# A change to a kernel

A Trainium2 kernel in raw Bass. Each change is traced through the code before it is run; then its result is given, and at the end why.

## The inputs

From the reference program:

~~~python
D_MODEL = 1024
BATCH = 1
SEQ = 256
DEPTH = 1
GRID_W = 64
CTX_LEN = 256
N_BRANCH = 3
BRANCH_WIDTH = D_MODEL // 2
POOL_WINDOWS = (2, 4, 8, 16)
POOL_GROUPS = len(POOL_WINDOWS)
POOL_GROUP_DIM = BRANCH_WIDTH // POOL_GROUPS
DIFF_HEAD_DIM = 64
DIFF_HEADS = BRANCH_WIDTH // (2 * DIFF_HEAD_DIM)
DIFF_V_DIM = 2 * DIFF_HEAD_DIM
DIFF_QK_WIDTH = DIFF_HEADS * 2 * DIFF_HEAD_DIM
DIFF_V_WIDTH = DIFF_HEADS * DIFF_V_DIM
ROPE_AXIS_FREQS = DIFF_HEAD_DIM // 4
ROPE_THETA = 10000.0
Q_BLOCK = 128
RWKV_HEAD = 64
RWKV_HEADS = BRANCH_WIDTH // RWKV_HEAD
RWKV_WIDTH = RWKV_HEADS * RWKV_HEAD
DECAY_LORA = 64
AAA_LORA = 64
GATE_LORA = 128
RWKV_SPLITS = (RWKV_WIDTH, RWKV_WIDTH, RWKV_WIDTH, 2 * DECAY_LORA, 2 * AAA_LORA, GATE_LORA)
RWKV_IN = 3 * RWKV_WIDTH + 2 * DECAY_LORA + 2 * AAA_LORA + GATE_LORA
IN_SPLITS = (BRANCH_WIDTH, DIFF_QK_WIDTH, DIFF_QK_WIDTH, DIFF_V_WIDTH, RWKV_IN, N_BRANCH * D_MODEL)
N_GROUPS = 4
EXPERTS_PER_GROUP = 8
TOP_K = 2
N_MOD = 6
def setup_inputs(seed=0):
    out = dict(first_inputs(seed))
    for name, value in second_inputs(seed + 1).items():
        if name != "x":
            out[name + "_2"] = value
    return out
def setup_inputs(seed=0):
    import zlib
    import numpy as np
    out = dict(_drawn_inputs(seed))
    spreads = {}
    factors = {'norm1_g': 2.801,
     'pool_scale': 2.903,
     'q_norm_g': 6.383,
     'k_norm_g': 5.819,
     'lambda_qk': 8.0,
     'subln_g': 4.424,
     'decay_w2': 4.473,
     'aaa_a2': 3.102,
     'k_k': 3.183,
     'gn_w': 6.814,
     'gn_b': 7.977,
     'mla_q_norm_2': 8.0,
     'mla_kv_norm_2': 8.0,
     'na_rel_bias_2': 28.394,
     'swa_sinks_2': 56.404}
    for name, (base, spread) in spreads.items():
        noise = np.random.default_rng([zlib.crc32(name.encode()), seed]).standard_normal(out[name].shape)
        drawn = base * np.exp(spread * noise) if base else spread * noise
        out[name] = jnp.asarray(drawn.astype(out[name].dtype))
    for name, factor in factors.items():
        out[name] = (out[name] * factor).astype(out[name].dtype)
    return out
~~~

## The kernel

This version passes the check below. Parts that the changes do not touch are left out, as marked.

~~~python
import math
from contextlib import ExitStack
import numpy as np
import concourse.bass as bass
from concourse import mybir
F32 = mybir.dt.float32
U32 = mybir.dt.uint32
I32 = mybir.dt.int32
ALU = mybir.AluOpType
ACT = mybir.ActivationFunctionType
AX = mybir.AxisListType.X
P = 128
D = 1024
KD = D // P
SEQ = 256
CTX = 256
T = CTX + SEQ
LAT = slice(CTX, T)
GRID_W = 64
EPS = 1e-6
GN_EPS = 64e-5
BW = 512
JT = BW // P
CH = 64
NCH = T // CH
NE, NG, EPG = 32, 4, 8
SLOTS = 64
FF = 2816
FT = FF // P
NRW = 15
RW_R, RW_K, RW_V, RW_W, RW_A, RW_G = 0, 4, 8, 12, 13, 14
LAM_INIT = 0.8 - 0.6 * math.exp(0.0)
LOG_DECAY = -math.exp(-0.5)
POOL_WINDOWS = (2, 4, 8, 16)
NEG = -1e30
TILE = 2048
UPT = TILE // P
RING = 6
EXP_TILES = 6
ROUTES = 2 * SEQ
ITEMS = (ROUTES + NE * (SLOTS - 1)) // SLOTS
ITEMS += ITEMS % 2
PAIR = 2 * SLOTS
BODY = 2 * EXP_TILES
# ... lines 45 to 59 left out
def constants():
# ... lines 61 to 68 left out
    c["restart"] = np.tile((np.arange(T) % CH != 0).astype(np.float32), (P, 1))
# ... lines 70 to 72 left out
        before = a < b if d == 0 else a > b
        upto = a <= b if d == 0 else a >= b
        after = a > b if d == 0 else a < b
# ... lines 76 to 80 left out
    c["iota"] = np.tile(np.arange(SLOTS, dtype=np.float32), (P, 1))
# ... lines 82 to 87 left out
        lo = np.clip(np.arange(SEQ) - w // 2, 0, SEQ - 1)
        hi = np.clip(np.arange(SEQ) + w // 2 - 1, 0, SEQ - 1)
        cnt.append(1.0 / (hi - lo + 1))
    c["cnt"] = np.tile(np.concatenate(cnt).astype(np.float32), (P, 1))
    return c
def offsets(widths):
    out, at = {}, 0
    for name, w in widths:
        out[name] = (at, w)
        at += w
    return out, at
LATE = ("cnt", "swa")
CONST_WIDTHS = [(n, v.shape[1]) for n, v in constants().items() if n not in LATE]
CONST_AT, CONST_W = offsets(CONST_WIDTHS)
PARAM_WIDTHS = [
# ... lines 103 to 107 left out
PARAM_AT, PARAM_W = offsets(PARAM_WIDTHS)
SW1_AT, SW1_W = offsets([("pool_w", 512), ("w2", 512), ("a2", 512), ("g2", 512), ("router", KD * 36)])
SW2_AT, SW2_W = offsets([("q_up", 2 * 768), ("uk", 512), ("uv", 512)])
SW_W = max(SW1_W, SW2_W)
N_ADA = 48 * KD
N_QKVP = 12 * KD + 32
N_RW = NRW * KD + KD
N_MERGE = KD * 3 * (KD + JT)
N_OUT = KD * KD
N_EVEN = 12 * KD + 32
N_FFN = FT * 2 * KD + KD * FT
N_ODD = 10 * KD
PRE = (3 * N_ADA + N_QKVP + N_RW + N_MERGE + N_OUT) // UPT
POST = (N_EVEN + N_OUT + N_FFN + N_ODD + N_OUT + N_FFN) // UPT
ADA = N_ADA // UPT
N_TILES = PRE + POST
for _n in (N_ADA, N_QKVP, N_RW, N_MERGE, N_OUT, N_EVEN, N_FFN, N_ODD):
    assert _n % UPT == 0
ARENA = 25344
EXTRA = ARENA - (BODY - RING) * TILE
class Side:
    def __init__(self, nc, eng, name, full, back, chain, reads, named):
        self.nc, self.eng, self.name = nc, eng, name
        self.full, self.back, self.chain = full, back, chain
        self.reads, self.named = reads, named
        self.n_back = self.n_chain = self.n_read = 0
        self.own = {}
        self.base, self.it, self.step = {}, None, {}
    def at(self, key, value):
        if self.it is None or key not in self.step:
            return value
        return value + self.it * self.step[key]
    def take(self):
        bank, n = self.reads[self.n_read]
        self.n_read += 1
        self.eng.wait_ge(self.full, self.at("full", n))
        return bank
    def gives(self, ins):
        ins.then_inc(self.back, 1)
        self.n_back += 1
        self.eng.wait_ge(self.back, self.at("back_" + self.name, self.n_back))
    def given(self, ins):
        ins.then_inc(self.back, 1)
        self.n_back += 1
    def does(self, ins):
        ins.then_inc(self.chain, 1)
        self.n_chain += 1
        self.eng.wait_ge(self.chain, self.at("chain_" + self.name, self.n_chain))
    def signals(self, ins, name):
        sem = self.named(name)
        ins.then_inc(sem, 1)
        self.own[name] = self.own.get(name, 0) + 1
        self.eng.wait_ge(sem, self.at(name, self.own[name]))
def build(nc, dram, out):
    with ExitStack() as ctx:
        def sb(name, cols, dt=F32):
            return ctx.enter_context(nc.sbuf_tensor(name, [P, cols], dt))
        sems = {}
        def S(name):
            if name not in sems:
                sems[name] = ctx.enter_context(nc.semaphore(name))
            return sems[name]
# ... lines 170 to 180 left out
        arena = sb("arena", ARENA)
# ... lines 182 to 187 left out
        MX, LM, GNC = 148, 80, 96
# ... lines 189 to 192 left out
        banks = [ctx.enter_context(nc.psum_tensor(f"bank{i}", [P, 512], F32)) for i in range(8)]
        H = Ht[:, :].rearrange("p (k t) -> p k t", k=KD)
        A = At[:, :].rearrange("p (k t) -> p k t", k=KD)
        def C(name):
            o, w = CONST_AT[name]
            return con[:, o:o + w]
        def Q(name, i=0, n=1):
            o, w = PARAM_AT[name]
            return par[:, o + i:o + i + n]
        def region(base, cols, pattern=None, **kw):
            v = arena[:, base:base + cols]
            return v.rearrange(pattern, **kw) if pattern else v
# ... lines 205 to 209 left out
        sw2 = {n: sw[:, o:o + w] for n, (o, w) in SW2_AT.items()}
        full, chain = S("product_complete"), {n: S(f"{n}_step") for n in ("act", "dve")}
        back = {n: S(f"{n}_gave_back") for n in ("act", "dve")}
        ring_full = [S(f"weights_in_{i}") for i in range(RING)]
        full_x, back_x = S("expert_product_complete"), {n: S(f"{n}_gave_back_expert") for n in ("act", "dve")}
        ring_x = [S(f"expert_weights_in_{i}") for i in range(BODY)]
        ORDER = ("act", "dve", "dve", "dve", "dve", "dve", "act", "act", "act", "dve", "dve", "act")
        PER = {"n": len(ORDER) + 2, "act": ORDER.count("act"), "dve": ORDER.count("dve")}
        free_x = []
        pairs_at = idx[0:1, 16:17]
        def rounds(eng):
            eng.wait_ge(S("listed"), 1)
            return eng.value_load(pairs_at, min_val=1, max_val=ITEMS // 2)
        reads = {"act": [], "dve": []}
        tile_free = []
        act_s = Side(nc, nc.scalar, "act", full, back["act"], chain["act"], reads["act"], S)
        dve_s = Side(nc, nc.vector, "dve", full, back["dve"], chain["dve"], reads["dve"], S)
        cond1 = region(22784, KD * 32, "p (k n) -> p k n", k=KD)
        cond2 = A[:, 4, 0:CTX].rearrange("p (k n) -> p k n", k=KD)
# ... lines 229 to 236 left out
        ATT = 8192
        xtok = region(ATT, 4096, "p (i n) -> p i n", i=4)
        sq_t = region(ATT + 4096, 4096, "p (k t) -> p k t", k=KD)
        LW = region(0, 4096, "p (x t) -> p x t", x=8)
        AG = region(4096, 4096, "p (x t) -> p x t", x=8)
        ARL = region(8192, 4096, "p (x c n) -> p x c n", x=8, c=4)
        ARC = region(12288, 2048, "p (x c n) -> p x c n", x=8, c=4)
        u_r = region(14336, 1024, "p (j t) -> p j t", j=4)
        u_k = region(15360, 2048, "p (j t) -> p j t", j=4)
        u_v = region(17408, 2048, "p (j t) -> p j t", j=4)
        u_w, u_a, u_g = region(19456, 512), region(19968, 512), region(20480, 256)
        KK = region(20736, 2048, "p (j t) -> p j t", j=4)
        TMP = 22784
        cumt, e1, e2, e3, e4 = (region(TMP + 512 * i, 512) for i in range(5))
        dch = small[:, 0:64].rearrange("p (x c) -> p x c", x=8)
        g_out = A[:, 0:4, 0:CTX]
        SC = {}
        for d, spans in enumerate((((15360, 2048), (19456, 1280)), ((20736, 2048), (22784, 2560)))):
            o, o2 = spans[0][0], spans[1][0]
            SC[d] = dict(
                BM=region(o, 512, "p (j n) -> p j n", j=4), KM=region(o + 512, 512, "p (j n) -> p j n", j=4),
                MA=region(o + 1024, 512, "p (j n) -> p j n", j=4),
                Ad=region(o + 1536, 256, "p (j n) -> p j n", j=4), Ao=region(o + 1792, 256, "p (j n) -> p j n", j=4),
                bt=region(o2, 256, "p (j n) -> p j n", j=4), kt=region(o2 + 256, 256, "p (j n) -> p j n", j=4),
                vt=region(o2 + 512, 256, "p (j n) -> p j n", j=4), Pt=region(o2 + 768, 256, "p (j n) -> p j n", j=4),
                X=region(o2 + 1024, 256, "p (j n) -> p j n", j=4))
            SC[d]["Uu"] = SC[d]["MA"][:, :, 0:64]
            SC[d]["state"] = sw[:, 1024 + 256 * d:1280 + 256 * d].rearrange("p (j n) -> p j n", j=4)
        ysum = sw[:, 0:1024].rearrange("p (c j n) -> p c j n", c=4, j=4)
        rk_t = u_r
        rwo = region(8192, 1024, "p (j t) -> p j t", j=4)
        ysq = region(9216, 1024, "p (x n) -> p x n", x=16)
        sig = region(0, 6 * 256, "p (x t) -> p x t", x=6)
        merged = region(1536, 2048, "p (k t) -> p k t", k=KD)
        sq_m = region(16640, 4096, "p (k t) -> p k t", k=KD)
        tok2 = region(0, 2048, "p (i n) -> p i n", i=2)
        yacc = region(2048, 2048, "p (i n) -> p i n", i=2)
        logit = region(4096, 72, "p (i n) -> p i n", i=2)
        msk = region(4168, 64, "p (i n) -> p i n", i=2)
        gat = region(4232, 64, "p (i n) -> p i n", i=2)
        posm = region(4296, 64, "p (i n) -> p i n", i=2)
        r8 = region(4360, 256)
        sel = region(4736, 2 * PAIR, "p (i n) -> p i n", i=2)
        selg = region(4992, 2 * PAIR, "p (i n) -> p i n", i=2)
        hte = region(5248, KD * PAIR)
        sgl, actv = region(6272, 512), region(7296, 512)
        actT = region(8320, 4 * PAIR)
# ... lines 284 to 320 left out
        def ktvt(d):
            o = 19456 if d == 0 else 22784
            return region(o + 256, 512)
        marks = {}
        def work(u, base):
            at = lambda o: [region(base + o + 512 * i, 512) for i in range(2)]
            return dict(p=at(1024 * (u % 3)), t=at(3072 + 1024 * (u % 2)),
                        nm=small[:, MX + 8 * (u % 4):MX + 8 * (u % 4) + 2],
                        den=small[:, MX + 8 * (u % 4) + 2:MX + 8 * (u % 4) + 4],
                        inv=small[:, MX + 8 * (u % 4) + 4:MX + 8 * (u % 4) + 6],
                        aux=small[:, MX + 8 * (u % 4) + 6:MX + 8 * (u % 4) + 8])
        def pair(u, base, qk, nk, pv, to, bias=None, sink=None, comb=False, need=()):
            return dict(work(u, base), qk=qk, nk=nk, pv=pv, out=to, bias=bias, sink=sink, comb=comb, need=need)
        HALF = (slice(0, 64), slice(64, 128))
        def diff_pairs():
            out = []
            for h in range(4):
                for qt in range(2):
                    qs = slice(qt * P, (qt + 1) * P)
                    out.append(pair(len(out), ATT, [(q_in[r, h, qs], k_in[r, h, :]) for r in HALF], T,
                                    [lambda x, h=h: v_in[:, x, h * P:(h + 1) * P]], w1a[:, h, qs], comb=True))
            return out
# ... lines 343 to 358 left out
        def swa_pairs():
            out = []
            for j in range(8):
                for qt in range(2):
                    qs, other = slice(qt * P, (qt + 1) * P), (1 - qt) * P
                    far = (CTX + other, swa_c[:, qt * SEQ + other:qt * SEQ + other + P])
                    out.append(pair(len(out), ATT2, [(oq[r, j, qs], okk[r, :]) for r in HALF], T,
                                    [lambda x, g=g: ov[:, x, g * 64:(g + 1) * 64] for g in range(2)],
                                    oo[:, j, qs], bias=[far, far], need=(("band_in", 16),), sink=j))
            return out
        scored = {}
        block = ctx.enter_context(nc.Block())
        def barrier(side, name, k):
            me = side if isinstance(side, str) else side.name
            eng = {"pe": nc.tensor, "act": nc.scalar, "dve": nc.vector}[me]
            if me != "pe":
                if side.n_back:
                    eng.wait_ge(side.back, side.n_back)
                if side.n_chain:
                    eng.wait_ge(side.chain, side.n_chain)
            eng.nop().then_inc(S(f"{me}_at_phase"), 1)
            for other in ("pe", "act", "dve"):
                if other != me:
                    eng.wait_ge(S(f"{other}_at_phase"), k)
        @block.tensor
        def _(pe):
            st = {"n": 0, "rr": 0, "unit": 0, "loop": None, "banks": 8, "full": full, "back": back, "ring": ring_full, "free": tile_free}
            gave = {"act": 0, "dve": 0}
            last_user = [None] * 8
            tpos = {"base": 0}
            def at(key, v):
                if st["loop"] is None:
                    return v
                it, step = st["loop"]
                return v + it * step[key]
            def job(reader, own=False):
                b = 7 if own else st["rr"] % st["banks"]
                st["rr"] += not own
                if last_user[b] is not None:
                    who, n = last_user[b]
                    pe.wait_ge(st["back"][who], at("back_" + who, n))
                return b, reader
            def done(j, last):
                b, reader = j
                last.then_inc(st["full"], 1)
                st["n"] += 1
                gave[reader] += 1
                last_user[b] = (reader, gave[reader])
                reads[reader].append((banks[b], st["n"]))
            def drained(*who):
                for w in who or ("act", "dve"):
                    if gave[w]:
                        pe.wait_ge(st["back"][w], at("back_" + w, gave[w]))
# ... lines 412 to 424 left out
            def mm(o, l, r, start, stop, **kw):
                return nc.tensor.matmul(o, l, r, start=start, stop=stop, **kw)
            def phase(k):
                if st["n"]:
                    pe.wait_ge(full, st["n"])
                barrier("pe", "", k)
            def modulation_out():
                pe.wait_ge(back["act"], st["rows"])
                j = job("dve")
                for c in range(4):
                    last = nc.tensor.transpose(banks[j[0]][:, c * P:(c + 1) * P], rs_t[:, c * P:(c + 1) * P], ident)
                done(j, last)
            def modulation(x, of, cond, flush=True):
                if x and x % KD == 0 and flush:
                    modulation_out()
                if x == of:
                    return
                k = x % KD
                if k == 0:
                    st["mod"] = job("act", own=True)
                b = banks[st["mod"][0]]
                ws = unit(UPT)
                for g in range(4):
                    last = mm(b[32 * g:32 * g + 32, :], cond[:, k, :], ws[:, g * 512:(g + 1) * 512],
                              k == 0, k == KD - 1)
                if k < KD - 1:
                    last.then_inc(full, 1)
                    st["n"] += 1
                else:
                    done(st["mod"], last)
                    st["rows"] = gave["act"]
            def transposes_in(src, cols, name):
                marks[name] = dict(gave)
                pe.wait_ge(S(name), 16)
                n = src.shape[1]
                for k in range(KD):
                    j = job("act")
                    for i in range(n):
                        last = nc.tensor.transpose(banks[j[0]][:, i * P:(i + 1) * P], src[:, i, k * P:(k + 1) * P], ident)
                    done(j, last)
# ... lines 465 to 482 left out
            def project(m_tiles, cols, reader, normed=None):
                n = cols.stop - cols.start
                for m in range(m_tiles):
                    j = job(reader)
                    for k in range(KD):
                        if normed and m == 0:
                            pe.wait_ge(S("normed_" + normed), k + 1)
                        last = mm(banks[j[0]][:, 0:n], unit(), A[:, k, cols], k == 0, k == KD - 1)
                    done(j, last)
            def project_tok(reader, src=A):
                w = [unit(4) for _ in range(KD)]
                st["free"][-2] = st["free"][-1] = st["n"] + 4
                for i in range(4):
                    j = job(reader)
                    for k in range(KD):
                        last = mm(banks[j[0]][:, :], src[:, k, i * P:(i + 1) * P], w[k], k == 0, k == KD - 1)
                    done(j, last)
# ... lines 500 to 543 left out
            def out_proj(src, n, name):
                marks[name] = dict(gave)
                for m in range(KD):
                    j = job("dve")
                    for k in range(KD):
                        last = mm(banks[j[0]][:, 0:n], unit(), src(k), k == 0, k == KD - 1)
                    done(j, last)
# ... lines 551 to 592 left out
            def rwkv_tile(m):
                if m < NRW:
                    project(1, LAT if m < RW_K else slice(0, T), "dve")
                else:
                    for k in range(KD):
                        unit()
                    st["free"][-1] = st["n"]
# ... lines 600 to 651 left out
            phase(2)
            def quad(o, l, r, start=True, stop=True):
                for hh in range(2):
                    h = slice(64 * hh, 64 * hh + 64)
                    last = mm(o[h], l[h], r[h], start, stop)
                return last
            later = iter(range(ADA, 2 * ADA + 1))
            modulate_later = lambda: modulation(next(later), 2 * ADA, cond2)
            for step in range(NCH):
                lat = step >= NCH // 2
                cs = [step, (3 - step) if not lat else (NCH - 1 - (step - 4))]
                two = 128 if lat else 64
                def ar(d, jt, c):
                    x = 4 * d + jt
                    return ARL[:, x, c - 4, :] if lat else ARC[:, x, c, :]
                tk = lambda c: slice(c * CH, (c + 1) * CH)
                ready = {}
                marks["step", step] = dict(gave)
                for d in range(2):
                    c = cs[d]
                    for src in (AG, LW):
                        j = job("dve")
                        b = banks[j[0]][:, :].rearrange("p (j n) -> p j n", j=4)
                        for jt in range(4):
                            last = quad(b[:, jt, 0:two], src[:, 4 * d + jt, tk(c)], ar(d, jt, c))
                        done(j, last)
                    j = job("dve")
                    b = banks[j[0]][:, :].rearrange("p (x j n) -> p x j n", x=2, j=4)
                    for jt in range(4):
                        quad(b[:, 0, jt, :], ar(d, jt, c)[:, 0:64], AG[:, 4 * d + jt, tk(c)])
                        last = quad(b[:, 1, jt, :], AG[:, 4 * d + jt, tk(c)], id2)
                    done(j, last)
                    j = job("act")
                    b = banks[j[0]][:, :].rearrange("p (x j n) -> p x j n", x=2, j=4)
                    for jt in range(4):
                        quad(b[:, 0, jt, :], LW[:, 4 * d + jt, tk(c)], id2)
                        last = quad(b[:, 1, jt, :], u_v[:, jt, tk(c)], id2)
                    done(j, last)
                    ready[d] = dict(gave)
                for level in range(5):
                    for d in range(2):
                        w = SC[d]
                        for who in ready[d]:
                            pe.wait_ge(back[who], ready[d][who])
                        if level > 0:
                            j = job("dve")
                            b = banks[j[0]][:, 0:256].rearrange("p (j n) -> p j n", j=4)
                            for jt in range(4):
                                last = quad(b[:, jt, :], w["MA"][:, jt, 64:128], w["Pt"][:, jt, :])
                            done(j, last)
                        if level < 4:
                            j = job("act")
                            b = banks[j[0]][:, :].rearrange("p (j n) -> p j n", j=4)
                            for jt in range(4):
                                mk = w["BM"][:, jt, 0:64] if level == 0 else w["MA"][:, jt, 0:64]
                                ak = w["Ad"][:, jt, :] if level == 0 else w["MA"][:, jt, 64:128]
                                if level < 3:
                                    quad(b[:, jt, 0:64], ak, mk)
                                last = quad(b[:, jt, 64:128], mk, ak)
                            done(j, last)
                        ready[d] = dict(gave)
                    if level % 2:
                        modulate_later()
                for d in range(2):
                    w = SC[d]
                    pe.wait_ge(back["dve"], ready[d]["dve"])
                    j = job("act")
                    b = banks[j[0]][:, :].rearrange("p (j n) -> p j n", j=4)
                    for jt in range(4):
                        quad(b[:, jt, 0:64], w["Ao"][:, jt, :], w["Pt"][:, jt, :])
                        last = quad(b[:, jt, 64:128], w["Pt"][:, jt, :], id2)
                    done(j, last)
                    ready[d] = dict(gave)
                for d in range(2):
                    w = SC[d]
                    pe.wait_ge(back["act"], ready[d]["act"])
                    j = job("dve")
                    b = banks[j[0]][:, 0:256].rearrange("p (j n) -> p j n", j=4)
                    for jt in range(4):
                        last = quad(b[:, jt, :], w["MA"][:, jt, 64:128], w["MA"][:, jt, 0:64])
                    done(j, last)
                    ready[d] = dict(gave)
                modulate_later()
                ready_x, ready_u = {}, {}
                for d in range(2):
                    w, c = SC[d], cs[d]
                    if step:
                        pe.wait_ge(S("state_ready"), 2 * (step - 1) + d + 1)
                    j = job("act")
                    b = banks[j[0]][:, 0:256].rearrange("p (j n) -> p j n", j=4)
                    for jt in range(4):
                        for hh in range(2):
                            h = slice(64 * hh, 64 * hh + 64)
                            if step:
                                mm(b[h, jt, :], ar(d, jt, c)[h, 0:64], w["state"][h, jt, :], True, False)
                            last = mm(b[h, jt, :], w["KM"][h, jt, 0:64], w["vt"][h, jt, :], not step, True)
                    done(j, last)
                    ready_x[d] = gave["act"]
                for d in range(2):
                    w = SC[d]
                    pe.wait_ge(back["act"], ready_x[d])
                    pe.wait_ge(back["dve"], ready[d]["dve"])
                    j = job("act")
                    b = banks[j[0]][:, 0:256].rearrange("p (j n) -> p j n", j=4)
                    for jt in range(4):
                        last = quad(b[:, jt, :], w["Pt"][:, jt, :], w["X"][:, jt, :])
                    done(j, last)
                    ready_u[d] = gave["act"]
                for d in range(2):
                    w, c = SC[d], cs[d]
                    pe.wait_ge(back["act"], ready_u[d])
                    if lat:
                        j = job("dve")
                        b = banks[j[0]][:, 0:256].rearrange("p (j n) -> p j n", j=4)
                        for jt in range(4):
                            for hh in range(2):
                                h = slice(64 * hh, 64 * hh + 64)
                                mm(b[h, jt, :], ar(d, jt, c)[h, 64:128], w["state"][h, jt, :], True, False)
                                mm(b[h, jt, :], w["BM"][h, jt, 64:128], w["Uu"][h, jt, :], False, False)
                                last = mm(b[h, jt, :], w["KM"][h, jt, 64:128], w["vt"][h, jt, :], False, True)
                        done(j, last)
                    if step < NCH - 1:
                        j = job("dve")
                        b = banks[j[0]][:, 0:256].rearrange("p (j n) -> p j n", j=4)
                        for jt in range(4):
                            for hh in range(2):
                                h = slice(64 * hh, 64 * hh + 64)
                                mm(b[h, jt, :], w["bt"][h, jt, :], w["Uu"][h, jt, :], True, False)
                                last = mm(b[h, jt, :], w["kt"][h, jt, :], w["vt"][h, jt, :], False, True)
                        done(j, last)
            modulate_later()
            st["banks"] = 8
            pe.wait_ge(S("y_normed"), 1)
            for half in range(2):
                j = job("dve")
                b = banks[j[0]][:, :].rearrange("p (j c n) -> p j c n", j=2, c=4)
                for j2 in range(2):
                    for c in range(4):
                        last = quad(b[:, j2, c, :], ysum[:, c, 2 * half + j2, :], id2)
                done(j, last)
            for jt in range(4):
# ... lines 793 to 857 left out
            def scatter(i):
                for half in range(2):
                    j = job("dve")
                    last = mm(banks[j[0]][:, :], pgt[:, i * P:(i + 1) * P], yex[:, half * 512:(half + 1) * 512],
                              True, True)
                    done(j, last)
            def gather(half):
                j = job("act")
                for k in range(4):
                    for i in range(2):
                        c = (4 * half + k) * P
                        last = mm(banks[j[0]][:, k * PAIR:(k + 1) * PAIR], tok2[:, i, c:c + P], sel[:, i, :],
                                  i == 0, i == 1)
                done(j, last)
# ... lines 872 to 882 left out
            with nc.tensor.Fori(0, n_rounds) as it:
                st["loop"] = (it, {"back_act": PER["act"], "back_dve": PER["dve"], "tile": 16})
                def two_experts(reader, src, tiles):
                    j = job(reader)
                    for t in range(tiles):
# ... lines 888 to 893 left out
                        if t < tiles - 1:
                            last.then_inc(st["full"], 1)
                            st["n"] += 1
                    done(j, last)
# ... lines 898 to 1025 left out
        def _(act):
# ... lines 1027 to 1034 left out
            def norm(name, sq, cols, after=None, lead=0):
                n = cols.stop - cols.start
                for k in range(KD):
                    if after:
                        act.wait_ge(back["dve"], marks[after]["dve"] + k + 1)
                    a.signals(f(sq[:, k, 0:n], H[:, k, cols], ACT.Square), "squared_" + name)
                b = a.take()
                a.gives(f(rs_t[:, 0:n // 4], b[:, 0:n // 4], ACT.Sqrt, bias=eps_c[:, 0:1], scale=1.0 / D))
            def modulate(name, cols, shift):
                for k in range(KD):
# ... lines 1045 to 1055 left out
            def copies(n, dst, scale=1.0):
                for x in range(n):
                    b = a.take()
                    o = dst(x)
                    a.given(f(o, view(b, o), ACT.Copy, scale=scale))
            def view(b, o):
                n = o.free_size()
                v = b[:, 0:n]
                if len(o.shape) == 3:
                    v = v.rearrange("p (a b) -> p a b", b=o.shape[2])
                return v
# ... lines 1067 to 1086 left out
            def modulation(x):
                if x % KD == KD - 1:
                    b = a.take()
                    a.given(f(rs_t[:, :], b[:, :], ACT.Copy))
# ... lines 1091 to 1105 left out
            for x in range(8):
# ... lines 1107 to 1112 left out
                b = a.take()
                a.gives(f(rs2[:, x % 2, 0:n], b[:, 0:n], ACT.Sqrt, bias=eps_c[:, 2:3] if x < 4 else eps_c[:, 0:1],
                          scale=1.0 if x < 4 else 1.0 / 64))
                modulation(KD + 2 * x + 1)
# ... lines 1117 to 1123 left out
            for h in range(4):
                act.wait_ge(S("diff_evac"), 1)
                a.signals(f(w1b[:, h, :], w1a[:, h, :], ACT.Square), "diff_sq")
                b = a.take()
                a.gives(f(dstd[:, h, :], b[:, 0:SEQ], ACT.Sqrt,
                          bias=eps_c[:, 0:1], scale=1.0 / P))
            barrier(a, "", 1)
# ... lines 1131 to 1138 left out
                    a.given(f(dst[:, x, :], b[:, :], ACT.Sigmoid, bias=Q(bias, x)))
            for jt in range(4):
                b = a.take()
                a.given(f(g_out[:, jt, :], b[:, 0:SEQ], ACT.Copy))
            for x in range(8):
                act.wait_ge(S("cumulated"), x + 1)
                f(dch[:, x, :], tots[:, x, :], ACT.Exp, scale=LOG_DECAY)
                f(e1, cumt, ACT.Exp, scale=LOG_DECAY)
                f(e2, e4, ACT.Exp, scale=LOG_DECAY)
                a.signals(f(e3, cumt, ACT.Exp, scale=-LOG_DECAY), "exps")
                if x in (2, 5, 7):
                    modulation(KD - 1)
            barrier(a, "", 2)
            later = iter(range(ADA, 2 * ADA))
            for step in range(NCH):
                for d in range(2):
                    b = a.take()
                    a.given(f(ktvt(d), b[:, :], ACT.Copy))
                for level in range(4):
                    for d in range(2):
                        b = a.take()[:, :].rearrange("p (j n) -> p j n", j=4)
                        lo = 0 if level < 3 else 64
                        a.given(f(SC[d]["MA"][:, :, lo:128], b[:, :, lo:128], ACT.Copy))
                    if level % 2:
                        modulation(next(later))
                for d in range(2):
                    b = a.take()[:, :].rearrange("p (j n) -> p j n", j=4)
                    a.given(f(SC[d]["MA"], b, ACT.Copy))
                modulation(next(later))
                for key in ("X", "Uu"):
                    for d in range(2):
                        b = a.take()[:, 0:256].rearrange("p (j n) -> p j n", j=4)
                        a.given(f(SC[d][key], b, ACT.Copy))
            act.wait_ge(S("y_var"), 1)
            a.signals(f(small[:, GNC:GNC + 16], small[:, GNC:GNC + 16], ACT.Sqrt, bias=eps_c[:, 1:2], scale=1.0 / 64),
                      "y_std")
            barrier(a, "", 3)
            for i in range(3 * KD):
                if i >= 6:
                    act.wait_ge(S("branch_mixed"), i - 5)
                b = a.take()
                a.given(f(sig[:, i % 6, :], b[:, 0:SEQ], ACT.Sigmoid))
            norm("n2", sq_m, LAT, after="res_n2")
# ... lines 1182 to 1198 left out
            outer = a.n_back
            a.full, a.back, a.n_back = full_x, back_x["act"], PER["act"]
            with nc.scalar.Fori(0, n_rounds) as it:
                a.it, a.step = it, {"full": PER["n"], "back_act": PER["act"], "back_dve": PER["dve"]}
                b = a.take()
                a.given(f(sgl, b[:, :], ACT.Silu))
# ... lines 1205 to 1212 left out
            a.it = None
            a.full, a.back, a.n_back = full, back["act"], outer
            act.wait_ge(back_x["act"], n_rounds * PER["act"] + PER["act"])
            barrier(a, "", 6)
# ... lines 1217 to 1230 left out
            for x in range(2):
                b = a.take()
                a.gives(f(osb[:, 4 + 3 * x, :] if x else rs_t[:, :], b[:, :], ACT.Sqrt, bias=eps_c[:, 0:1],
                          scale=1.0 / (256 if x == 0 else 128)))
            for h in range(0, 8, 2):
# ... lines 1236 to 1248 left out
            def ffn(n, name):
                for g in range(FT):
                    if g >= 2:
                        act.wait_ge(back["dve"], marks[name]["dve"] + g - 1)
                    b = a.take()
                    a.given(f(sgf[:, g % 2, 0:n], b[:, 0:n], ACT.Silu))
# ... lines 1255 to 1276 left out
        def _(dve):
            v = dve_s
            V = nc.vector
            tt, ts, stt = V.tensor_tensor, V.tensor_scalar, V.scalar_tensor_tensor
            ADD, SUB, MUL, MAX, EQ = ALU.add, ALU.subtract, ALU.mult, ALU.max, ALU.is_equal
# ... lines 1282 to 1288 left out
            def modulation(x, m, bias):
                if x and x % KD == 0:
                    g = slice(32 * (x // KD - 1), 32 * (x // KD))
                    b = v.take()[:, :].rearrange("p (c g r) -> p c g r", c=4, g=4)[:, :, :, 0:2]
                    mv_, bv = (z[:, g].rearrange("p (g c x) -> p c g x", c=4, g=4) for z in (m, bias))
                    v.given(tt(mv_, b, bv, ADD))
# ... lines 1295 to 1297 left out
                def coefficients():
                    sc = m[:, 16 * part:16 * part + 16]
                    v.does(ts(coef[:, 0:16], sc, 1.0, None, ADD))
                    if g is not None:
                        cv = coef[:, 0:16].rearrange("p (k x) -> p k x", x=2)
                        v.does(tt(cv, cv, g.unsqueeze(2).broadcast_to((P, KD, 2)), MUL))
# ... lines 1304 to 1324 left out
            def attention(name, pairs):
                n = len(pairs)
                for u in range(n + 4):
# ... lines 1328 to 1331 left out
                    if u < n:
                        it = pairs[u]
                        nk, nm = it["nk"], it["nm"]
                        for x, (b, count) in enumerate(scored[name][u][0]):
                            dve.wait_ge(full, count)
                            ins = V.tensor_reduce(nm[:, x:x + 1], b[:, 0:nk], AX, MAX, negate=True)
                            if it["sink"] is None:
# ... lines 1339 to 1361 left out
            def rotate(dst, cos, sin, tmp, name=None, rows=slice(0, P)):
                b = v.take()[rows, 0:dst.free_size()]
                if len(dst.shape) == 3:
                    b = b.rearrange("p (h t) -> p h t", h=dst.shape[1])
                v.gives(tt(tmp, b, sin, MUL))
                v.does(tt(dst, dst, cos, MUL))
                ins = tt(dst, dst, tmp, ADD)
                v.signals(ins, name) if name else v.does(ins)
# ... lines 1370 to 1404 left out
            def keys_squared(jt):
                e = e1 if jt % 2 == 0 else e2
                v.does(ts(KK[:, jt, :], u_k[:, jt, :], Q("k_k", jt), None, MUL))
                v.signals(tt(e, KK[:, jt, :], KK[:, jt, :], MUL), "kk_sq")
            def unit_keys(jt):
                dve.wait_ge(back["act"], marks["keys_rooted"][jt])
                r = e3 if jt % 2 == 0 else e4
                v.does(ts(r, r, 1e-12, None, MAX))
                v.does(V.reciprocal(r, r))
                v.signals(tt(KK[:, jt, :], KK[:, jt, :], r, MUL), "kk_unit")
            def shift(m):
# ... lines 1416 to 1426 left out
                v.does(stt(out=ds[:, :, 1:SEQ], in0=ss[:, :, 0:SEQ - 1], scalar=Q("mu0", m), in1=ds[:, :, 1:SEQ],
                           op0=MUL, op1=ADD))
                v.gives(stt(out=ds[:, :, 0:SEQ - 1], in0=ss[:, :, 1:SEQ], scalar=Q("mu1", m),
                            in1=ds[:, :, 0:SEQ - 1], op0=MUL, op1=ADD))
            for x in range(8):
# ... lines 1432 to 1500 left out
            def modulate_later():
                x = next(later)
                if x <= ADA:
                    modulation(x, mod2a, Q("mod_b0", 0, 96))
                else:
                    modulation(x - ADA, mod2b, Q("mod_b1", 0, 96))
            for step in range(NCH):
                lat = step >= NCH // 2
                cs = [step, (3 - step) if not lat else (NCH - 1 - (step - 4))]
                two = 128 if lat else 64
                bc = lambda mk: mk.unsqueeze(1).broadcast_to((P, 4, mk.shape[1]))
                j4 = lambda b, n=512: b[:, 0:n].rearrange("p (j n) -> p j n", j=4)
                for d in range(2):
                    w = SC[d]
                    b = v.take()
                    v.gives(tt(w["BM"][:, :, 0:two], j4(b)[:, :, 0:two], bc(C(f"mB{d}")[:, 0:two]), MUL))
                    tt(w["Pt"], w["BM"][:, :, 0:64], bc(C("eye64")), ADD)
                    b = v.take()
                    v.given(tt(w["KM"][:, :, 0:two], j4(b)[:, :, 0:two], bc(C(f"mK{d}")[:, 0:two]), MUL))
                    b = v.take()
                    tt(w["Ad"], j4(b, 256), bc(C(f"mA{d}")[:, 0:64]), MUL)
                    tt(w["Ao"], j4(b, 256), bc(C(f"mA{d}")[:, 64:128]), MUL)
                    v.given(V.tensor_copy(w["bt"], b[:, 256:512].rearrange("p (j n) -> p j n", j=4)))
                dve.wait_ge(back["dve"], v.n_back)
                for level in range(1, 6):
                    for d in range(2):
                        b = v.take()
                        v.gives(tt(SC[d]["Pt"], SC[d]["Pt"], j4(b, 256), ADD))
                    if level % 2:
                        modulate_later()
                for d in range(2):
                    w, c = SC[d], cs[d]
                    if lat:
                        b = v.take()
                        y = ysum[:, c - 4, :, :]
                        if step < 6:
                            v.gives(V.tensor_copy(y, j4(b, 256)))
                        else:
                            v.gives(tt(y, y, j4(b, 256), ADD))
                    if step < NCH - 1:
                        b = v.take()
                        dd = dch[:, 4 * d:4 * d + 4, c].unsqueeze(2).broadcast_to((P, 4, 64))
                        if step:
                            v.gives(tt(w["state"], w["state"], j4(b, 256), ADD))
                            v.signals(tt(w["state"], w["state"], dd, MUL), "state_ready")
                        else:
                            v.gives(V.tensor_copy(w["state"], j4(b, 256)))
                            v.signals(tt(w["state"], w["state"], dd, MUL), "state_ready")
            modulate_later()
# ... lines 1550 to 1560 left out
            for half in range(2):
                b = v.take()[:, :].rearrange("p (j t) -> p j t", j=2)
                for x in range(2):
                    jt = 2 * half + x
                    ins = ts(rwo[:, jt, :], b[:, x, :], Q("gn_w", jt), Q("gn_b", jt), MUL, ADD)
                v.gives(ins)
            for jt in range(4):
                b = v.take()
                v.gives(tt(bon[:, 0:SEQ], b[:, 0:SEQ], u_v[:, jt, LAT], MUL))
                v.does(tt(rwo[:, jt, :], rwo[:, jt, :], bon[:, 0:SEQ], ADD))
                v.does(tt(rwo[:, jt, :], rwo[:, jt, :], g_out[:, jt, :], MUL))
            barrier(v, "", 3)
            for m in range(KD):
                for n in range(3):
# ... lines 1575 to 1577 left out
                    s_ = sig[:, i % 6, :]
                    v.gives(tt(s_, s_, b[:, 0:SEQ], MUL))
                    if n == 0:
                        ins = V.tensor_copy(merged[:, m, :], s_)
# ... lines 1582 to 1602 left out
            for i in range(2):
                b = v.take()
                v.gives(V.tensor_copy(logit[:, i, :], b[:, 0:36]))
            for i in range(2):
                l8, m8, f8, le8 = r8[:, 0:8], r8[:, 8:16], r8[:, 16:24], r8[:, 24:32]
# ... lines 1608 to 1631 left out
                v.does(tt(r8[:, 42:43], r8[:, 41:42], ex, MUL))
                o1, o2 = r8[:, 112:144], r8[:, 144:176]
                io = C("iota")[:, 0:32]
                v.does(ts(o1, io, f8[:, 0:1], None, EQ))
                v.does(ts(o2, io, f8[:, 1:2], None, EQ))
                v.does(tt(msk[:, i, :], o1, o2, ADD))
                v.does(ts(gat[:, i, :], o1, r8[:, 41:42], None, MUL))
                v.does(stt(out=gat[:, i, :], in0=o2, scalar=r8[:, 42:43], in1=gat[:, i, :], op0=MUL, op1=ADD))
            v.signals(V.memset(small[:, LM + 5:LM + 6], 0.0), "routed")
            b = v.take()
            cnt_b = b
            v.gives(ts(posm, b[:, 0:64].rearrange("p (i n) -> p i n", i=2), 1.0, None, ADD))
            v.does(tt(posm, posm, msk, MUL))
            v.does(ts(posm, posm, -1.0, None, ADD))
# ... lines 1646 to 1652 left out
            v.does(V.tensor_copy(lcol[:, 5:6], b[:, 1:2]))
            v.gives(V.tensor_copy(lcol[0:NE, 2:3], b[0:NE, 0:1]))
            v.does(ts(item64[:, 0:ITEMS // 2], C("iota")[:, 0:ITEMS // 2], 2.0, lcol[:, 5:6], MUL, ALU.is_lt))
            v.does(V.tensor_reduce(lcol[:, 6:7], item64[:, 0:ITEMS // 2], AX, ADD))
# ... lines 1657 to 1664 left out
            v.does(ts(slotT[0:NE, :], b[0:NE, 0:SEQ], lcol[0:NE, 4:5], None, ADD))
            v.gives(V.tensor_copy(gateT[0:NE, :], b[0:NE, SEQ:2 * SEQ]))
            b = v.take()
            v.does(V.memset(picked, -1.0))
# ... lines 1669 to 1678 left out
            def chosen(pair, to, weighted):
                for i in range(2):
                    for x in range(2):
                        c = slice(SLOTS * x, SLOTS * (x + 1))
                        at = bass.ds(pair * 2 + x, 1)
                        if weighted:
                            ins = ts(to[:, i, c], C("iota"), picked[:, i, at], weight[:, i, at], EQ, MUL)
                        else:
                            ins = ts(to[:, i, c], C("iota"), picked[:, i, at], None, EQ)
                return ins
# ... lines 1689 to 1693 left out
            def scattered(i):
                for half in range(2):
                    b = v.take()
                    y = yacc[:, i, half * 512:(half + 1) * 512]
                    v.given(tt(y, y, b[:, :], ADD))
# ... lines 1699 to 1756 left out
            def ffn(n, name, m):
                for g in range(FT):
                    b = v.take()
                    dve.wait_ge(back["act"], marks[name]["act"] + g + 1)
                    v.given(tt(hid[:, g, 0:n], sgf[:, g % 2, 0:n], b[:, 0:n], MUL))
                residual(m, 5, slice(T - n, T))
# ... lines 1763 to 1775 left out
        def _(sp):
            w = dram["w"]
            def load(t, src=None):
                s = t % RING
                return sp.dma_start(ring[:, s * TILE:(s + 1) * TILE], w[t] if src is None else src)\
                    .then_inc(ring_full[s], 16)
            def straight(lo, hi):
                for t in range(lo, hi):
                    if t >= RING:
                        sp.wait_ge(full, tile_free[t - RING])
                    load(t, w[t + NE * EXP_TILES if t >= PRE else t])
            def expert_of(item):
                return sp.value_load(item_expert[0:1, item], min_val=0, max_val=NE - 1)
            sp.wait_ge(S("x_in"), 16)
            straight(0, PRE)
            sp.wait_ge(full, tile_free[PRE - 1])
            n_rounds = rounds(sp)
            with nc.sync.Fori(0, n_rounds) as it:
# ... lines 1794 to 1801 left out
def pack(inputs):
    g = {k: np.asarray(v) for k, v in inputs.items()}
    def units(w):
        k, m = w.shape
        return w.reshape(k // P, P, m // P, P).transpose(2, 0, 1, 3).reshape(-1, P, P)
    def wide(w):
        k, n = w.shape
        return w.reshape(k // P, P, n // P, P).transpose(0, 2, 1, 3).reshape(-1, P, P)
    def slabs(w):
        k, m = w.shape
        return w.reshape(k // P, P, m // TILE, UPT, P).transpose(2, 0, 3, 1, 4).reshape(-1, P, P)
# ... lines 1813 to 1828 left out
    def ffn(l):
        gu, out = g["ffn_w_gate_up_2"][l], []
        a, b = (units(z).reshape(FT, KD, P, P) for z in (gu[:, :FF], gu[:, FF:]))
        for f in range(FT):
            out += [a[f], b[f]]
        return out + [units(g["ffn_w_down_2"][l])]
# ... lines 1835 to 1848 left out
    par = {
# ... lines 1850 to 1852 left out
        "q_norm_g": col(np.tile(g["q_norm_g"][0], 2)), "k_norm_g": col(np.tile(g["k_norm_g"][0], 2)),
# ... lines 1854 to 1882 left out
def program(nc, arrays):
    dram = {n: nc.dram_tensor("in_" + n, a.shape, F32, kind="ExternalInput").ap() for n, a in arrays.items()}
    out = nc.dram_tensor("out_0", (SEQ, D), F32, kind="ExternalOutput").ap()
    build(nc, dram, out.rearrange("(i p) n -> p i n", p=P))
def kernel(**inputs):
    import concourse.bacc as bacc
    from concourse.bass_utils import run_bass_kernel_spmd
    arrays = {n: np.ascontiguousarray(a, dtype=np.float32) for n, a in pack(inputs).items()}
    nc = bacc.Bacc("TRN2", target_bir_lowering=False, num_devices=1)
    program(nc, arrays)
    r = run_bass_kernel_spmd(nc, [{"in_" + n: a for n, a in arrays.items()}], core_ids=[0])
    return r.results[0]["out_0"].reshape(1, SEQ, D)
~~~

## The check

Each version is built for the chip and then run in the instruction-level simulator with its race detector on. The run must end, and the outputs must be finite and agree with the reference within bounds. A version can fail by a data race, a semaphore race, a deadlock, NaN or inf, wrong values, a read of memory that it has not written, or a refusal by the build. The simulator fills memory that was never written with NaN and refuses most reads of bytes that still belong to an earlier tile.

## Change 1, to the kernel above

~~~diff
--- before.py
+++ after.py
@@ -255,11 +255,11 @@
             o, o2 = spans[0][0], spans[1][0]
             SC[d] = dict(
                 BM=region(o, 512, "p (j n) -> p j n", j=4), KM=region(o + 512, 512, "p (j n) -> p j n", j=4),
-                MA=region(o + 1024, 512, "p (j n) -> p j n", j=4),
-                Ad=region(o + 1536, 256, "p (j n) -> p j n", j=4), Ao=region(o + 1792, 256, "p (j n) -> p j n", j=4),
+                PMA=region(o + 1024, 768, "p (j n) -> p j n", j=4), X=region(o + 1792, 256, "p (j n) -> p j n", j=4),
                 bt=region(o2, 256, "p (j n) -> p j n", j=4), kt=region(o2 + 256, 256, "p (j n) -> p j n", j=4),
-                vt=region(o2 + 512, 256, "p (j n) -> p j n", j=4), Pt=region(o2 + 768, 256, "p (j n) -> p j n", j=4),
-                X=region(o2 + 1024, 256, "p (j n) -> p j n", j=4))
+                vt=region(o2 + 512, 256, "p (j n) -> p j n", j=4),
+                Ad=region(o2 + 768, 256, "p (j n) -> p j n", j=4), Ao=region(o2 + 1024, 256, "p (j n) -> p j n", j=4))
+            SC[d]["Pt"], SC[d]["MA"] = SC[d]["PMA"][:, :, 0:64], SC[d]["PMA"][:, :, 64:192]
             SC[d]["Uu"] = SC[d]["MA"][:, :, 0:64]
             SC[d]["state"] = sw[:, 1024 + 256 * d:1280 + 256 * d].rearrange("p (j n) -> p j n", j=4)
         ysum = sw[:, 0:1024].rearrange("p (c j n) -> p c j n", c=4, j=4)
@@ -693,22 +693,24 @@
                         w = SC[d]
                         for who in ready[d]:
                             pe.wait_ge(back[who], ready[d][who])
-                        if level > 0:
-                            j = job("dve")
-                            b = banks[j[0]][:, 0:256].rearrange("p (j n) -> p j n", j=4)
-                            for jt in range(4):
-                                last = quad(b[:, jt, :], w["MA"][:, jt, 64:128], w["Pt"][:, jt, :])
-                            done(j, last)
                         if level < 4:
                             j = job("act")
                             b = banks[j[0]][:, :].rearrange("p (j n) -> p j n", j=4)
                             for jt in range(4):
                                 mk = w["BM"][:, jt, 0:64] if level == 0 else w["MA"][:, jt, 0:64]
                                 ak = w["Ad"][:, jt, :] if level == 0 else w["MA"][:, jt, 64:128]
-                                if level < 3:
+                                if level == 0:
                                     quad(b[:, jt, 0:64], ak, mk)
                                 last = quad(b[:, jt, 64:128], mk, ak)
                             done(j, last)
+                        if level > 0:
+                            j = job("dve")
+                            wide = 128 if level < 3 else 64
+                            b = banks[j[0]][:, 0:4 * wide].rearrange("p (j n) -> p j n", j=4)
+                            for jt in range(4):
+                                last = quad(b[:, jt, :], w["MA"][:, jt, 64:128], w["PMA"][:, jt, 0:wide])
+                            done(j, last)
+                            marks["multiplied", step, level, d] = st["n"]
                         ready[d] = dict(gave)
                     if level % 2:
                         modulate_later()
@@ -1157,7 +1159,9 @@
                 for level in range(4):
                     for d in range(2):
                         b = a.take()[:, :].rearrange("p (j n) -> p j n", j=4)
-                        lo = 0 if level < 3 else 64
+                        lo = 0 if level == 0 else 64
+                        if level:
+                            act.wait_ge(full, marks["multiplied", step, level, d])
                         a.given(f(SC[d]["MA"][:, :, lo:128], b[:, :, lo:128], ACT.Copy))
                     if level % 2:
                         modulation(next(later))
@@ -1525,7 +1529,12 @@
                 for level in range(1, 6):
                     for d in range(2):
                         b = v.take()
-                        v.gives(tt(SC[d]["Pt"], SC[d]["Pt"], j4(b, 256), ADD))
+                        w = SC[d]
+                        if level in (1, 2):
+                            V.tensor_copy(w["MA"][:, :, 0:64], j4(b)[:, :, 64:128])
+                            v.gives(tt(w["Pt"], w["Pt"], j4(b)[:, :, 0:64], ADD))
+                        else:
+                            v.gives(tt(w["Pt"], w["Pt"], j4(b, 256), ADD))
                     if level % 2:
                         modulate_later()
                 for d in range(2):
~~~

### Trace

1. Hunks, in order.
   - (a) The `SC` map: `MA`, `Ad`, `Ao`, `Pt` and `X` move inside the arena. The new `PMA` is 768 columns, with `Pt` as `PMA[:, :, 0:64]` and `MA` as `PMA[:, :, 64:192]`.
   - (b) PE levels: the act job now precedes the dve job, and the square goes to act only at level 0. The dve job is 128 wide at levels 1 and 2, and a mark `("multiplied", step, level, d)` records `st["n"]`.
   - (c) ACT: it copies only the upper half at levels 1 to 3, after a further wait on `full`.
   - (d) DVE: at levels 1 and 2 it also copies the square into `MA[:, :, 0:64]`.

2. Addresses for d=0.
   - From o=15360: BM 15360–15872, KM to 16384, PMA to 17152, X 17152–17408. `u_v` starts at 17408.
   - From o2=19456: bt to 19712, kt to 19968, vt to 20224, Ad to 20480, Ao to 20736. `KK`, which is d=1's o, starts at 20736.
   - For d=1, o=20736 ends at 22784 and o2=22784 ends at 24064.
   - The union of bytes is the same as before. `ktvt` at o2+256 for 512 columns still covers exactly kt and vt.
   - Earlier users (among them `u_k`, `u_w`, `u_a`, `u_g`, `KK`, `cumt`, `e1`, `e2`) all lie before phase 2, where `phase(2)` and the barriers stand.

3. Names and shapes. 768 columns split by j=4 gives 192 per row, so `MA[:, jt, 64:128]` is PMA columns 128:192 and `PMA[:, jt, 0:128]` is Pt followed by the low half of MA. `Uu` is still `MA[:, :, 0:64]`, defined after `MA`. Dim 0 remains one row per partition and later dims are element steps inside the row, so the views are ordinary 3-D operands.

4. Is the algebra unchanged? Call M_k the low half and A_k the upper half, its transpose.
   - A quad gives l.T @ r. The old square was `quad(b[:, jt, 0:64], ak, mk)`, which is A_k.T @ M_k. The old Pt product was A_k.T @ Pt.
   - Both have the same left operand, so one 128-wide product with right operand [Pt, M_k] yields [A_k.T Pt, M_{k+1}].
   - Level 0: act makes M_1 and A_1.
   - Level 1: act makes A_2, DVE takes M_2. Level 2: A_3 and M_3. Level 3: A_4 only, with `wide` 64. Level 4: Pt only.
   - Formerly `level < 3` also made M_1, M_2 and M_3. DVE's `level in (1, 2)` takes columns 64:128 in exactly the two levels where they were written. The values agree.

5. PSUM extents. At levels 1 and 2 the dve job writes `banks[...][:, 0:512]` and DVE reads `j4(b)` with n=512, rows of 128. At levels 3 and 4 it is 256 columns, read by `j4(b, 256)`. DVE's level 5 meets the later `0:256` job, left alone. On act jobs at levels 1 to 3 only columns 64:128 of each row are written, and `lo = 0 if level == 0 else 64` reads only those. Each matmul writes 128 fp32 columns at most, inside one bank, with start and stop both true; nothing accumulates across jt, so the bit clearing between slices does no harm.

6. Do the reader lists still pair up? Within one reader the order is d0, d1 at each level, as ACT and DVE consume it: act levels 0–3, dve levels 1–4 and then the extra product. Only the interleaving between readers changed, and `reads` is kept per reader with the `n` recorded in `done`. `modulate_later` still runs after levels 1 and 3 on every side.

7. ACT overwrites the upper half of MA while the dve job, issued after the act job, still reads it. Is this ordered? `act.wait_ge(full, marks["multiplied", step, level, d])` waits for the count of that dve job. The Trainium skill states that MATMULs complete in program order, so the count means the dve job's reads and the act job's reads are over. The mark is set for levels 1 to 4, ACT asks for 1 to 3, and the PE block is traced first, as other marks already require. At level 0 no dve job exists and `if level:` skips the wait.

8. DVE writes the low half of MA at level 1 or 2. Readers are the act job of that level (`mk`) and the dve job itself (right operand). DVE's `v.take()` waits for the dve job, which comes later on PE; both reads are then complete. ACT's level-0 write of the same bytes reached PE through the `ready[d]` wait on `back["act"]`, then DVE through `full`. That write-after-write is ordered.

9. Does the next level see both halves? `ready[d] = dict(gave)` is taken after both jobs, and PE waits for each `who`. The act give covers A; the dve give is on the Pt add, while the preceding `V.tensor_copy` carries no increment. Does the add's completion cover the copy? The skill describes VectorE's queue as strict FIFO, and says the next op does not start until the pipe empties; the add shares no written bytes with the copy, so the stale same-engine read hazard does not arise. The signal is on the later engine instruction, not on a sequencer nop.

10. Concurrent neighbours: ACT writes PMA columns 128:192 of each row while DVE writes 0:64 and 64:128. These are disjoint bytes in interleaved strides, and the PSUM banks they read are different jobs' banks. How finely the detector compares strided ranges is not shown; byte for byte there is no overlap.

11. Could the new ACT wait close a cycle? Act level L for d waits for the following dve job. That job needs a bank whose last user is several jobs back (`st["banks"]` is left out at the start of the phase, restored to 8 after it), plus `ready[d]`, already passed by the act job. At a ring of seven the previous user belongs to the preceding level, evacuated without the current act copy. Example at level 1: d0 act, d0 dve, d1 act, d1 dve; ACT's d0 copy waits only for job two, and PE issues job two without it. No cycle.

12. Later uses. The `Ao` job waits `ready[d]["dve"]` from level 4; ACT then writes all of MA, after PE has finished level 4's reads by `full` order. Its low half was last read at level 3. In the extra product PE reads MA, and later `Uu` overwrites the low half after a job that follows it on PE. Moved `X` is written by ACT before the Pt·X job, gated by `ready_u` and `back["act"]`. `Ad` and `Ao` are written before the give PE awaits.

13. Across steps: DVE's first writes to BM, Pt, Ad and Ao of step s+1 follow `v.take()` of jobs issued after step s's last reads on PE. ACT's level-0 write over `Uu` follows a PE job later than the bt·Uu reads. The last step (7) omits the state job only, untouched here.

14. Legality: the added tensor_copy reads one PSUM tensor and writes fp32 SBUF; the add has one PSUM input. The PE operands are SBUF in, PSUM out.

15. Weighing: no fault survives. The riskiest new access is ACT's write of MA's upper half beside the widened dve product, closed by the `multiplied` wait; next is DVE's low-half copy, closed by `v.take()` on the later PE job. The residue is a detector coarse on strides, or left-out lines. Forecast: the version should pass.

Verdict before the run: it passes the check (chance of passing: 88 in 100).

### Result

The version passed the check. It also gave the right result on a Trainium2 chip.

## Why change 1 passed

A near version failed with a data race:

~~~text
RaceCondition: Single-core race (core 0)
WRITE(arena) without proper synchronization with prior op READ(arena) which is PE instruction #809, but this WRITE is only synchronized with PE instructions through #808.
Prior Instruction I-1150 :  PE Matmult wait:S[dve_gave_back]>=45 out=[dt.float32@bank4_set+64:[[512, 64], [1, 64]]] in=[dt.float32@arena_set+16512:[[25344, 64], [1, 64]], dt.float32@arena_set+16448:[[25344, 64], [1, 64]]] start_tensor_calc=True stop_tensor_calc=True tile_size=(64, 64) tile_position=(0, 0) 
[cut]
~~~

From that version to this one:

~~~diff
--- before.py
+++ after.py
@@ -694,11 +694,4 @@
                         for who in ready[d]:
                             pe.wait_ge(back[who], ready[d][who])
-                        if level > 0:
-                            j = job("dve")
-                            wide = 128 if level < 3 else 64
-                            b = banks[j[0]][:, 0:4 * wide].rearrange("p (j n) -> p j n", j=4)
-                            for jt in range(4):
-                                last = quad(b[:, jt, :], w["MA"][:, jt, 64:128], w["PMA"][:, jt, 0:wide])
-                            done(j, last)
                         if level < 4:
                             j = job("act")
@@ -711,4 +704,12 @@
                                 last = quad(b[:, jt, 64:128], mk, ak)
                             done(j, last)
+                        if level > 0:
+                            j = job("dve")
+                            wide = 128 if level < 3 else 64
+                            b = banks[j[0]][:, 0:4 * wide].rearrange("p (j n) -> p j n", j=4)
+                            for jt in range(4):
+                                last = quad(b[:, jt, :], w["MA"][:, jt, 64:128], w["PMA"][:, jt, 0:wide])
+                            done(j, last)
+                            marks["multiplied", step, level, d] = st["n"]
                         ready[d] = dict(gave)
                     if level % 2:
@@ -1160,4 +1161,6 @@
                         b = a.take()[:, :].rearrange("p (j n) -> p j n", j=4)
                         lo = 0 if level == 0 else 64
+                        if level:
+                            act.wait_ge(full, marks["multiplied", step, level, d])
                         a.given(f(SC[d]["MA"][:, :, lo:128], b[:, :, lo:128], ACT.Copy))
                     if level % 2:
~~~

The tightest spot is `V.tensor_copy(w["MA"][:, :, 0:64], ...)`: at levels 1 and 2 DVE overwrites the low half that the act job also reads as `mk`. DVE's `v.take()` waits on `full` for the dve job alone. That is enough here because the dve job is now issued after the act job and matmuls complete in program order (skill page), so its count also covers the `mk` reads.

In the near version the dve job came first. The message names the unprotected read: for d=0, `PMA` starts at 16384, so 16448 is jt=0's low half and 16512 its upper half, and the output at column 64 is `quad(b[:, jt, 64:128], mk, ak)`. That is the act job's matmul, PE #809, while the write was ordered only through #808. The writing instruction is cut off; likely it is DVE's copy, since ACT's own take covers the act job.

Swapping the jobs exposes the opposite hazard: ACT would overwrite the upper half while the dve job reads it. `act.wait_ge(full, marks["multiplied", step, level, d])` closes that. The new order without this wait was not run. The deciding rule, that a wait covers PE reads only up to the counted job, comes from the code and the message.

The trace in hindsight. Step 8 decided it, with step 7 for the opposite half. Step 9 is false in "the next op does not start until the pipe empties": the Vector page adds that a next op that is not held starts earlier. The pass does not settle that point by itself; the chip result only shows that run was right. Step 11 is false in "the previous user belongs to the preceding level": with four jobs per level and seven back, in most steps level 3's first three jobs reach back to level 1, and only its fourth reaches level 2; no cycle follows either way. Its ring of seven rested on a left-out line. Step 12 is false in "gated by `ready_u`": the Pt·X job waits on `ready_x[d]`. The pass settles step 10's doubt about interleaved strides in the simulator.

To carry over. When a second engine starts overwriting an operand in place, list every PE job that reads those bytes and check that the count the writer waits for belongs to the last of them in issue order or to a later PE job; after reordering the jobs, repeat this for the other writer.
